# A change to a kernel

A Trainium2 kernel in raw Bass. Each change is traced through the code before it is run; then its result is given, and at the end why.

## The inputs

From the reference program:

~~~python
D_MODEL = 1024
BATCH = 1
SEQ = 512
DEPTH = 1
DEC_BATCH = 8
DEC_SEQ = 1
PAST_LEN = 2048
PAGE_SIZE = 128
H_A = 4
DK_A = 128
DV_A = 128
W_QK_A = H_A * DK_A
W_V_A = H_A * DV_A
C_CONV = 2 * W_QK_A + W_V_A
CONV_W = 4
CHUNK = 64
H_B = 8
HD_B = 64
W_B = H_B * HD_B
MOBA_BLOCK = 256
MOBA_TOPK = 3
Q_BLOCK = 64
ROPE_THETA = 500000.0
ROT_DIM = HD_B // 4
D_FF = 4 * D_MODEL
EPS = 1e-6
SPLIT_SIZES = (C_CONV, W_V_A, H_A, H_A, W_B, W_B, W_B, D_MODEL, D_MODEL)
N_IN = C_CONV + W_V_A + 2 * H_A + 3 * W_B + 2 * D_MODEL
F32 = jnp.float32
kernel_name = 'hybrid_gated_delta_moba_step'
_drawn_inputs = setup_inputs
def setup_inputs(seed: int = 0) -> dict:
    key = jax.random.key(seed)
    keys = jax.random.split(key, 20)
    n_pages = PAST_LEN // PAGE_SIZE
    n_pool = (DEC_BATCH * n_pages * 5) // 4
    def normal(k, shape, scale):
        return jax.random.normal(k, shape, F32) * scale
    def gain(k, shape):
        return 1.0 + normal(k, shape, 0.02)
    perm = jax.random.permutation(keys[4], n_pool)
    page_table = perm[:DEC_BATCH * n_pages].reshape(DEC_BATCH, n_pages).astype(jnp.int32)
    dt = jnp.exp(jax.random.uniform(keys[9], (DEPTH, H_A), F32, math.log(1e-3), math.log(1e-1)))
    return {
        'x_prompt': normal(keys[0], (BATCH, SEQ, D_MODEL), 1.0),
        'x_sample': normal(keys[1], (DEC_BATCH, DEC_SEQ, D_MODEL), 1.0),
        'cache_k': normal(keys[2], (DEPTH, n_pool, PAGE_SIZE, H_B, HD_B), 1.0),
        'cache_v': normal(keys[3], (DEPTH, n_pool, PAGE_SIZE, H_B, HD_B), 1.0),
        'page_table': page_table,
        'state_delta': normal(keys[5], (DEPTH, DEC_BATCH, H_A, DK_A, DV_A), 0.05),
        'state_conv': normal(keys[6], (DEPTH, DEC_BATCH, CONV_W - 1, C_CONV), 1.0),
        'norm1_w': gain(keys[7], (DEPTH, D_MODEL)),
        'w_in': normal(keys[8], (DEPTH, D_MODEL, N_IN), D_MODEL ** -0.5),
        'conv_w': normal(keys[10], (DEPTH, CONV_W, C_CONV), CONV_W ** -0.5),
        'a_log': jnp.log(jax.random.uniform(keys[11], (DEPTH, H_A), F32, 1.0, 16.0)),
        'dt_bias': dt + jnp.log(-jnp.expm1(-dt)),
        'delta_norm_w': gain(keys[12], (DEPTH, DV_A)),
        'w_proj_a': normal(keys[13], (DEPTH, W_V_A, D_MODEL), W_V_A ** -0.5),
        'w_proj_b': normal(keys[14], (DEPTH, W_B, D_MODEL), W_B ** -0.5),
        'w_out': normal(keys[15], (DEPTH, D_MODEL, D_MODEL), D_MODEL ** -0.5),
        'norm2_w': gain(keys[16], (DEPTH, D_MODEL)),
        'w_up': normal(keys[17], (DEPTH, D_MODEL, D_FF), D_MODEL ** -0.5),
        'w_down': normal(keys[18], (DEPTH, D_FF, D_MODEL), D_FF ** -0.5),
        'norm_f_w': gain(keys[19], (D_MODEL,)),
    }
def setup_inputs(seed=0):
    import zlib
    import numpy as np
    out = dict(_drawn_inputs(seed))
    spreads = {}
    factors = {'delta_norm_w': 65.478,
     'norm2_w': 9.353,
     'norm_f_w': 23.397,
     'cache_k': 4.447,
     'cache_v': 4.073}
    for name, (base, spread) in spreads.items():
        noise = np.random.default_rng([zlib.crc32(name.encode()), seed]).standard_normal(out[name].shape)
        drawn = base * np.exp(spread * noise) if base else spread * noise
        out[name] = jnp.asarray(drawn.astype(out[name].dtype))
    for name, factor in factors.items():
        out[name] = (out[name] * factor).astype(out[name].dtype)
    return out
~~~

## The kernel

This version passes the check below. Parts that the changes do not touch are left out, as marked.

~~~python
from contextlib import ExitStack
import numpy as np
import concourse.bass as bass
from concourse import mybir
ALU = mybir.AluOpType
ACT = mybir.ActivationFunctionType
AX = mybir.AxisListType
F32 = mybir.dt.float32
F32R = mybir.dt.float32r
I32 = mybir.dt.int32
U8 = mybir.dt.uint8
P = 128
DM = 1024
SEQ = 512
NS = 8
NT = SEQ + NS
# ... lines 17 to 23 left out
HB, DB = 8, 64
# ... lines 25 to 31 left out
BIG = 1e30
CHUNK = 128
NCH = SEQ // CHUNK
NORM_AT, TURN_AT = 0, 2
NA = HB * SEQ // P
# ... lines 37 to 40 left out
          + [("k", j, C_K + P * j) for j in range(4)] + [("v", j, C_V + P * j) for j in range(4)]
          + [("c", j, P * j) for j in range(12)] + [("z", j, C_Z + P * j) for j in range(4)])
N1 = len(UNITS1)
U_GATE = N1
U_MERGE = U_GATE + 16
# ... lines 46 to 52 stand in the diff
LEVELS = 7
TILES = (4, 0, 1, 2, 3)
SPLIT_ORDER = (0, 2, 1, 3, 4, 6, 5, 7)
STAGES = (["sums", "decays", "turn", "products", "start"]
          + [f"{part}{lv}" for lv in range(1, LEVELS) for part in ("left", "right")]
# ... lines 58 to 81 left out
def delta_fill():
# ... lines 83 to 86 left out
    for i, at in enumerate(quarters):
        fill[at].append(("gate", 5 + i))
    for name, at in (("sm_prep", 2), ("sm_bcast", 4), ("sm_bc", 4), ("sm_turn", 8), ("sm_delta", 9), ("sm_osq", 10), ("sm_osum", 12),
                     ("sm_oms", 13), ("sel_turn", 15), ("sel_red", 16), ("sel2_turn", 17), ("select", 18), ("bias", 20),
# ... lines 91 to 93 left out
    for u, at in ((3, 3), (4, 6), (5, 14), (6, 19), (7, 30), (8, 47), (9, 60)):
        fill[at].insert(0, ("low", u))
# ... lines 96 to 102 left out
        at = 24 + 13 * r // 5 + (r == 24)
# ... lines 104 to 108 left out
    return fill
R_N1, R_N2, R_CW, R_DN, R_NF, R_N = 0, 8, 16, 64, 65, 73
def constants():
    i = np.arange(P)
    c = np.zeros((P, K_N), np.float32)
# ... lines 114 to 120 stand in the diff
    pos = np.full((5, P), PAST, np.float32)
    pos[:4] = np.arange(SEQ).reshape(4, P)
    ang = pos.T[:, :, None] * inv
# ... lines 124 to 136 stand in the diff
    def __call__(self, ins):
        self.n = self.n + 1
        ins.then_inc(self.sem, 1)
        self.eng.wait_ge(self.sem, self.n)
def hybrid_step(nc, const_f, const_m, x_prompt, x_sample, cache_k, cache_v, page_table, state_delta, state_conv,
# ... lines 142 to 149 left out
    with ExitStack() as ctx:
        pos = [16512]
        def at(name, shape, dt=F32, offset=None):
            size = int(np.prod(shape[1:])) * (1 if dt == U8 else 4)
            if offset is None:
                offset = pos[0]
                pos[0] += (size + 31) // 32 * 32
            return nc.alloc_sbuf_tensor_at(name, shape, dt, offset=offset)
# ... lines 158 to 165 left out
        ht_at = pos[0]
        ht = at("ht", [P, KT, NT])
        gate_a = at("gate_a", [P, 8, NT], F32, ht_at)
        prob = at("prob", [P, 2, 512], F32, ht_at)
        probt = at("probt", [P, 2, 512], F32, ht_at + 4096)
# ... lines 171 to 177 stand in the diff
        dtb = at("dtb", [P, HA])
        ss = at("ss", [P, 8])
        rstd = at("rstd", [P, 8])
        ba = at("ba", [P, 5, 8])
# ... lines 182 to 194 left out
        nbias = at("nbias", [P, 3])
# ... lines 196 to 233 left out
        mtqk = at("mtqk", [P, 4, 2 * WB], F32, r2 + 16640)
        junk = at("junk", [P, DM], F32, r2 + 16640)
        xn = at("xn", [P, 2, NT], F32, r2 + 16640 + 4096)
        r1 = pos[0]
# ... lines 238 to 244 stand in the diff
        xin = at("xin", [P, 5, DM], F32, r1 + 28672)
        wr = at("wr", [R_N, P], F32, r1 + 28672 + 20480)
        yn = at("yn", [P, 5, DM], F32, r1 + 28672 + 20480 + 512)
        state = at("state", [P, NS * HA, DA], F32, r2)
        dbc = at("dbc", [P, DA, NS * HA], F32, r2 + 16640)
        zs = at("zs", [P, 4, NT], F32, r1 + 53248)
        mts = at("mts", [NS, 3 * WB], F32, r1 + 53248)
        mq = at("mq", [P, 2, NT], F32, r1 + 77952)
        scr = at("scr", [3 * NS, CC], F32, r1 + 70144)
        rtmp = at("rtmp", [P, 2, SEQ], F32, r1 + 28672)
        otmp = at("otmp", [NS, WB], F32, r1 + 32768)
        qt = at("qt", [P, 4, SEQ], F32, r1 + 61568)
        kt = at("kt", [P, 4, SEQ], F32, r1 + 69760)
        d0 = r1 + 61568
        qgt = at("qgt", [P, 2, HA, P], F32, d0)
        Dm = at("Dm", [P, 2, HA, P], F32, d0 + 4096)
        Em = at("Em", [P, 2, HA, P], F32, d0 + 8192)
        An = at("An", [P, 2, HA, P], F32, d0 + 12288)
# ... lines 263 to 268 left out
        mh = at("mh", [P, KT, NT], F32R, r1)
        ml = at("ml", [P, KT, NT], F32R, r1 + 16640)
        sga = at("sga", [P, NT], F32, r1 + 53248)
        sgb = at("sgb", [P, NT], F32, r1 + 55328)
        mx_ = at("mx_", [P, NT], F32, r1 + 57408)
        sqh = at("sqh", [P, 2, NT], F32, r1 + 33280)
        ssum = at("ssum", [P, NT], F32, r1 + 37440)
        rel = at("rel", [P, 2, NT], F32, r1 + 39520)
        uu = at("uu", [P, 2, NT], F32, r1 + 43680)
        ys = at("ys", [NS, DM], F32, r1 + 61568)
        assert r1 + 82208 <= 229376, r1 + 82208
        ps = ctx.enter_context(nc.psum_tensor("ps", [P, 8 * 512], F32))
        def bank(b, n=512, rows=P):
            return ps[0:rows, b * 512:b * 512 + n]
        def unit_ps(b):
            return ps[:, b * 1024 + 256:b * 1024 + 256 + NT]
        ident, ones = cf[:, K_ID:K_ID + P], cf[:, K_ONE:K_ONE + P]
# ... lines 286 to 289 left out
        (c_landed, x_landed0, x_landed1, x_landed2, x_landed3, x_landed4, pt_landed, st_landed, stored, stored_kv,
         stored_cs, ht_kept, ht_landed, id_landed, wr_landed, qb_kept, qb_landed, qb_rest) = [sem(n) for n in (
            "c_landed", "x_landed0", "x_landed1", "x_landed2", "x_landed3", "x_landed4", "pt_landed", "st_landed",
# ... lines 293 to 299 left out
        names = """x_squares eps_set x_roots y_ready y_turned ht_turned ht_out xn_ready xh_out xl_out mq_turned mt_out mts_out vn_out rope_k
            k_prod k_red tap_out conv_out th_out silu_out tm_turned tm_out qk_turned qk_out att_sums att_max att_exp pt_turned
            pt_out att_pv onb_h_out onb_l_out sel_turned pv_done sq_out sq_red gb_sums
            dec_in dec_n dec_t gl_out q_scaled qg_scaled k_scaled k_ready q_turned qt_out qg_turned
            qgt_out ktr_turned kt_out kk_sums an_ready qk_sums qkt_ready eye_in d_ready e_turned e_out lv_q0 lv_q1 lv_q_out0 lv_q_out1
# ... lines 305 to 308 left out
        S = {n: sem(n) for n in names}
# ... lines 310 to 373 left out
        def score_bank(n, cols=512):
            return bank(4 + n % 2, cols)
# ... lines 376 to 393 left out
        def _(sp):
            sp.dma_start(cf[:, 0:P], const_f[:, 0:P]).then_inc(id_landed, 16)
            sp.dma_start(xin[0:NS, 4, :], xs).then_inc(x_landed[4], 16)
            for t in range(4):
                sp.dma_start(xin[:, t, :], xp[t * P:(t + 1) * P, :]).then_inc(x_landed[t], 16)
# ... lines 399 to 405 stand in the diff
            load_unit(sp, 2)
            load_unit(sp, 3)
            sp.dma_start(pt[:], page_table.rearrange("b n -> (b n)").rearrange("(o n) -> o n", o=1)).then_inc(pt_landed, 16)
            sp.dma_start(sc_sample[0, :, 0:2, :], state_conv[0, :, 1:3, :]).then_inc(stored, 16)
            sp.wait_ge(pt_landed, 16)
# ... lines 411 to 521 left out
        def _(g):
            g.wait_ge(qb_landed, 16)
            link = Link(g, g_own)
            rope = cf[:, K_ROPE:K_PAGE].rearrange("p (t c) -> p t c", t=5)
# ... lines 526 to 566 left out
            def new_row_factors():
                g.wait_ge(*done("sm_eg"))
                g.wait_ge(*done("gate_ready"))
                eye3 = bc(cf[0:NS, K_ID:K_ID + NS].rearrange("r (b o) -> r b o", o=1), [NS, NS, HA])
# ... lines 571 to 578 left out
            def upper_decays(c):
# ... lines 580 to 583 left out
                g.tensor_tensor(qkt[:, p], An[:, p], bc(cf[:, K_TRI:K_TRI + P].rearrange("p (o t) -> p o t", o=1), [P, HA, P]),
# ... lines 585 to 657 left out
        def _(act):
# ... lines 659 to 667 left out
            for i, t in enumerate(TILES):
                n = P if t < 4 else NS
                act.wait_ge(x_landed[t], 16)
                A(junk[0:n, :], xin[0:n, t, :], ACT.Square, scale=DM ** -0.5, accum_out=ss[0:n, t:t + 1])\
                    .then_inc(S["x_squares"], 1)
                act.wait_ge(S["x_squares"], i + 1)
                A(rstd[0:n, t:t + 1], ss[0:n, t:t + 1], ACT.Sqrt, bias=eps[0:n]).then_inc(S["x_roots"], 1)
            act.wait_ge(S["xn_ready"], 1)
            A(xh[:, :, SEQ:NT], xn[:, 0, 0:KT * NS].rearrange("p (k b) -> p k b", k=KT), ACT.Copy)\
                .then_inc(S["xh_out"], 1)
            split_high(act, 0)
            for half in range(2):
                act.wait_ge(S["y_turned"], 3 + 2 * half)
                for i, k in enumerate(SPLIT_ORDER):
                    act.wait_ge(S["xl_out"], KT * half + max(i, 1))
                    A(token_half(xh[:, k], half), turned_half(k, half), ACT.Copy,
                      scale=fw[:, R_N1 + k:R_N1 + k + 1]).then_inc(S["xh_out"], 1)
# ... lines 685 to 705 left out
            def head_out(n):
                act.wait_ge(S["qk_turned"], n + 1)
                A((qt if n < 4 else kt)[:, n % 4], bank(7), ACT.Copy, scale=ATT_SCALE if n < 4 else 1.0)\
                    .then_inc(S["qk_out"], 1)
            for u, (kind, j, _) in enumerate(UNITS1[:U_C]):
# ... lines 711 to 721 left out
                if kind in "qkv":
# ... lines 723 to 726 left out
                    if kind == "v":
                        act.wait_ge(unit_out, u + 1)
                        A(vnew_s[:, j], mq[:, m % 2, SEQ:NT], ACT.Copy).then_inc(S["vn_out"], 1)
# ... lines 730 to 735 left out
                if u == 7:
                    act.wait_ge(*done("ba_out"))
                    A(beta[:], ba[:, :, 0:HA], ACT.Tanh, scale=0.5).then_inc(*did("sig_out"))
                    link(A(alog[:], alog[:], ACT.Exp))
                    act.wait_ge(*done("sp_in"))
                    link(A(gt[:], gt[:], ACT.Exp, scale=-1.0))
                    A(gt[:], gt[:], ACT.Ln, bias=1.0).then_inc(*did("sp_out"))
                if U_TURN <= u:
                    head_out(u - U_TURN + u // 12)
                if u == 12:
                    split_high(act, 14)
                    act.wait_ge(*done("gc_out"))
                    A(egc[:], gc[:], ACT.Exp).then_inc(*did("egc_out"))
            def conv_taps(m):
# ... lines 750 to 752 left out
                A(cvr[:, m % 2], woven_ps(m)[:, 0:SEQ], ACT.Copy, scale=fw[:, R_CW + 36 + m:R_CW + 37 + m])\
                    .then_inc(S["tap_out"], 1)
                A(tail[:, m], woven_ps(m)[:, SEQ - 3:NT], ACT.Copy).then_inc(unit_out, 1)
            def conv_tanh(m):
                act.wait_ge(S["conv_out"], m + 1)
                act.wait_ge(unit_out, U_C + m + 1)
                A(woven_ps(m)[:, 0:SEQ], cvr[:, m % 2], ACT.Tanh).then_inc(S["th_out"], 1)
            def z_tanh(m):
                act.wait_ge(unit_done, U_C + m + 1)
                A(zs[:, m - NC12], woven_ps(m), ACT.Tanh, scale=0.5).then_inc(unit_out, 1)
# ... lines 763 to 767 left out
                A(probt[:, n % 2, 0:M], bank(6, M), ACT.Copy).then_inc(S["pt_out"], 1)
            def exp_scores(n):
                N = (n // HB + 1) * P
                if n == 0:
                    act.wait_ge(ht_kept, 16)
# ... lines 773 to 779 stand in the diff
                if c == 0:
                    act.wait_ge(stored_kv, 64)
                A(onb_h[:, :, c * P:(c + 1) * P], turn_bank.rearrange("p (t c) -> p t c", t=4),
                  ACT.Copy).then_inc(S["onb_h_out"], 1)
            turned_out(11)
            head_out(7)
            exp_scores(0)
            for n in range(NA):
# ... lines 788 to 809 left out
                if n == 24:
                    A(eg8[:], gg[0:NS, 4, :], ACT.Exp).then_inc(*did("sm_eg"))
# ... lines 812 to 834 left out
            A(bank(4, 64), bank(4, 64), ACT.Sqrt, bias=eps[:])
            act.wait_ge(S["sq_red"], NCH)
            A(qks[:], qks[:], ACT.Sqrt, bias=eps[:]).then_inc(*did("ssr_out"))
            A(ss[:, 0:1], eps[:], ACT.Tanh)
            act.wait_ge(S["k_scaled"], 1)
            for i, scaled in ((0, "q_scaled"), (1, "k_scaled")):
                for h in range(HA):
                    part = tm[:, 1, i * 512 + h * DA:i * 512 + (h + 1) * DA]
                    last = A(part, part, ACT.Copy, scale=qks[:, 1, HA * i + h:HA * i + h + 1])
# ... lines 844 to 847 left out
            def gate(n):
# ... lines 849 to 854 left out
                A((gate_a if n < 8 else gate_b)[:, n % 8], gate_ps(n), ACT.Tanh, scale=0.5).then_inc(S["gate_out"], 1)
# ... lines 856 to 860 left out
            def decays(c):
                p, X = c % 2, by_head(slot_banks(c % 2)[0])
# ... lines 863 to 865 left out
                A(glx[:, c, 0:HA], X[:, :, P - 1], ACT.Exp).then_inc(S["dec_in"], 1)
                for h in range(HA):
                    last = A(An[:, p, h], X[:, h], ACT.Abs, scale=-1.0, bias=gc[:, c, h:h + 1])
                last.then_inc(S["dec_in"], 1)
                act.wait_ge(S["dec_in"], 2 * c + 2)
                A(An[:, p], An[:, p], ACT.Exp, scale=-1.0).then_inc(S["dec_n"], 1)
                act.wait_ge(S["dec_n"], c + 1)
                A(glx[:, c, HA:], An[:, p, :, P - 1], ACT.Copy).then_inc(S["gl_out"], 1)
                if c < 2:
                    act.wait_ge(S["q_scaled"], c + 1)
                    for h in range(HA):
                        last = A(sq_[p][:, h], tm[:, c, h * DA:(h + 1) * DA], ACT.Copy, scale=egc[:, c, h:h + 1])
                    last.then_inc(S["qg_scaled"], 1)
            filled = delta_fill()
            for i, (stage, c) in enumerate(delta_order()):
                p, rep = c % 2, c // 2
                lv = int(stage[-1]) if stage[-1].isdigit() else 0
                n_lv = (LEVELS - 1) * rep + lv
                X, Y = (by_head(b) for b in slot_banks(p))
# ... lines 885 to 887 left out
                elif stage == "turn":
                    act.wait_ge(S["q_turned"], c + 1)
                    A(Dm[:, p], X, ACT.Copy).then_inc(S["qt_out"], 1)
                    act.wait_ge(S["ktr_turned"], c + 1)
                    A(Em[:, p], Y, ACT.Copy).then_inc(S["kt_out"], 1)
                elif stage == "products":
                    act.wait_ge(S["qk_sums"], c + 1)
                    A(Dm[:, p], bc(ident.rearrange("p (o t) -> p o t", o=1), [P, HA, P]), ACT.Copy).then_inc(S["eye_in"], 1)
                elif stage == "start":
                    act.wait_ge(S["e_turned"], c + 1)
                    A(Em[:, p], Y, ACT.Copy).then_inc(S["e_out"], 1)
                    act.wait_ge(S["qg_turned"], c + 1)
                    A(qgt[:, p], X, ACT.Copy).then_inc(S["qgt_out"], 1)
                elif stage.startswith("left"):
                    if lv > 1:
                        act.wait_ge(S[f"lv_d{p}"], (LEVELS - 2) * rep + lv - 1)
                        if lv < LEVELS - 1:
                            A(Dm[:, p], Y, ACT.Copy).then_inc(S[f"lv_d_out{p}"], 1)
                        else:
                            A(Dm[0:64, p, :, 0:64], Y[0:64, :, 0:64], ACT.Copy).then_inc(S[f"lv_d_out{p}"], 1)
                    act.wait_ge(S[f"lv_q{p}"], n_lv)
                    if lv < LEVELS - 1:
                        A(sq_[p][:], X, ACT.Copy).then_inc(S[f"lv_q_out{p}"], 1)
                    else:
                        A(sq_[p][0:64, :, 64:P], X[0:64, :, 64:P], ACT.Copy).then_inc(S[f"lv_q_out{p}"], 1)
                elif stage == "inverse_k":
                    act.wait_ge(S["wt_sums"], c + 1)
                    A(Dm[:, p], X, ACT.Copy).then_inc(S["wt_out"], 1)
                elif stage == "new_v":
                    act.wait_ge(S["vn_sums"], c + 1)
                    A(An[:, p], Y, ACT.Copy).then_inc(S["vn_new"], 1)
                elif stage == "new_state":
# ... lines 920 to 922 left out
                    A(sq_[p][:], Y, ACT.Square).then_inc(S["osq_out"], 1)
# ... lines 924 to 926 left out
                elif stage == "keep_out":
# ... lines 928 to 930 left out
                    A(ona_h[:, :, c * P:(c + 1) * P], An[:, p], ACT.Copy).then_inc(S["ona_h_out"], 1)
                    if c == 0:
                        A(ss[:, 0:1], eps[:], ACT.Tanh)
                for what, k in filled[i]:
# ... lines 935 to 946 left out
                    elif what == "sm_oh":
                        act.wait_ge(*done("sm_on"))
                        A(ona_h[:, :, SEQ:NT], sn[:].rearrange("p (h b) -> p h b", h=HA), ACT.Copy).then_inc(*did("sm_oh"))
                    elif what == "lg_exp":
                        act.wait_ge(*done("lg_biased"))
                        A(lg[:], lg[:], ACT.Exp, scale=ATT_SCALE).then_inc(*did("lg_exp"))
                        A(own[:], own[:], ACT.Exp, scale=ATT_SCALE).then_inc(*did("own_exp"))
# ... lines 954 to 967 left out
            A(onb_h[:, :, SEQ:NT], s4[:, 0:32].rearrange("p (c b) -> p c b", c=4), ACT.Copy).then_inc(*did("os_h"))
            gate(15)
            for j in range(8):
                split_high(act, U_MERGE + j + 2)
                act.wait_ge(S["mix_ready"], j + 1)
                A(mh[:, j], mx_[:], ACT.Copy, scale=0.5).then_inc(S["mh_out"], 1)
            for j in range(8):
# ... lines 975 to 979 left out
                A(xh[:, j], ht[:, j], ACT.Copy, scale=fw[:, R_N2 + j:R_N2 + j + 1]).then_inc(S["hx_h"], 1)
            def mlp(g, last=False):
                for i in range(16):
# ... lines 983 to 992 left out
                    if last and i >= 8:
# ... lines 994 to 1004 left out
                        A(hw[:, j], ht[:, j], ACT.Copy, scale=fw[:, R_NF + j:R_NF + j + 1]).then_inc(S["hw_out"], 1)
# ... lines 1006 to 1012 left out
            A(rstd[:, 0:4], ps[:, 1024:1028], ACT.Sqrt, bias=eps[:], scale=1.0 / DM).then_inc(S["yf_root"], 1)
            A(rstd[0:NS, 4:5], ps[0:NS, 1028:1029], ACT.Sqrt, bias=eps[0:NS], scale=1.0 / DM).then_inc(S["yf_root"], 1)
            act.wait_ge(S["yf_inv"], 1)
            for i, (t, turned, first) in enumerate(((0, 2, 0), (2, 4, 1024))):
                act.wait_ge(S["yt_turned"], turned)
                A(yy[:, t], ps[:, first:first + DM], ACT.Copy, scale=rstd[:, t:t + 1]).then_inc(S["y_act"], 1)
# ... lines 1019 to 1021 left out
        def _(v):
# ... lines 1023 to 1043 left out
            TT(xl[:, :, SEQ:NT], xn[:, 0, 0:KT * NS].rearrange("p (k b) -> p k b", k=KT),
               xh[:, :, SEQ:NT].bitcast(F32), ALU.subtract).then_inc(S["xl_out"], 1)
# ... lines 1046 to 1060 left out
            v.wait_ge(c_landed, 16 * 5)
            v.tensor_copy(cm[:], cmf[:]).then_inc(*did("masks_out"))
            def reduce_keys(n0, n):
                for i in range(n0, n0 + n):
                    b, r = divmod(i, 8)
                    v.wait_ge(S["k_prod"], i + 1)
                    v.tensor_reduce(lg[:, b, :, 2 * r:2 * r + 2].rearrange("p h g -> p g h"),
                                    ring[:, i % 4].rearrange("p g (h d) -> p g h d", d=DB), AX.X, ALU.add)\
                        .then_inc(S["k_red"], 1)
            rope = cf[:, K_ROPE:K_PAGE].rearrange("p (t c) -> p t c", t=5)
# ... lines 1071 to 1090 left out
            def conv(m):
# ... lines 1092 to 1095 left out
                for back in (1, 2, 3):
                    ins = STT(c[:, back:SEQ], x[:, 0:SEQ - back], w[3 - back], c[:, back:SEQ], ALU.mult, ALU.add)
# ... lines 1098 to 1101 left out
            def conv_silu(m):
                v.wait_ge(S["th_out"], m + 1)
                v.wait_ge(S["conv_out"], m + 1)
                STT(cvr[:, m % 2], woven_ps(m)[:, 0:SEQ], 1.0, cvr[:, m % 2], ALU.add, ALU.mult)\
# ... lines 1106 to 1154 left out
                if q_t:
                    v.wait_ge(S["att_turned"], q_t)
                v.wait_ge(S["att_pv"], HB * (q_t + 1))
                TT(att_n[:].rearrange("p (h d) -> p h d", h=HB), rows_bank.rearrange("p (h d) -> p h d", h=HB),
                   bc(rrs[:].rearrange("p (h o) -> p h o", o=1), [P, HB, DB]), ALU.mult).then_inc(S["att_norm"], 1)
# ... lines 1160 to 1170 stand in the diff
            for n in range(NA):
                q_t, h = divmod(n, HB)
                m = (n - 1) // 2
                if n + 1 < NA:
                    maxima(n + 1)
# ... lines 1176 to 1183 left out
                if n == 0:
                    v.wait_ge(S["rope_k"], 4)
                    v.tensor_reduce(own[:], otmp[:].rearrange("b (h d) -> b h d", d=DB), AX.X, ALU.add)\
# ... lines 1187 to 1192 left out
                if n >= 25 and n % 2:
                    c = (n - 25) // 2
                    v.wait_ge(S["sq_out"], c + 1)
                    v.tensor_reduce(qks[:, c], sqc[:], AX.X, ALU.add).then_inc(S["sq_red"], 1)
# ... lines 1197 to 1243 left out
            def new_gated():
# ... lines 1245 to 1247 left out
                STT(sn[:].rearrange("p (h b) -> p h b", h=HA), so[:].rearrange("p (b h) -> p h b", h=HA),
                    fw[:, R_DN:R_DN + 1], zs[:, :, SEQ:NT], ALU.mult, ALU.mult).then_inc(*did("sm_on"))
            def new_low():
                v.wait_ge(*done("sm_oh"))
                TT(ona_l[:, :, SEQ:NT], sn[:].rearrange("p (h b) -> p h b", h=HA), ona_h[:, :, SEQ:NT].bitcast(F32),
                   ALU.subtract).then_inc(*did("sm_onl"))
            def reduce_pages():
                for half in range(2):
                    v.wait_ge(S["sel_turned"], half + 1)
                    src = bank(6 + half).rearrange("p (b l) -> p b l", b=4)
                    link(v.tensor_reduce(s1[:, 4 * half:4 * half + 4], src, AX.X, ALU.max))
                    ins = v.tensor_reduce(s1[:, 8 + 4 * half:12 + 4 * half], src, AX.X, ALU.add)
# ... lines 1260 to 1263 left out
            def select_blocks():
# ... lines 1265 to 1278 left out
                before = bc(cf[0:NS, K_LT8:K_LT8 + 64].rearrange("b (o n) -> b o n", o=1), [NS, HB, 64])
# ... lines 1280 to 1282 left out
                link(v.tensor_reduce(sel[:], gcmp[:].rearrange("b (n m) -> b n m", m=NBLK), AX.X, ALU.add))
                link(TS(sel[:], sel[:], TOPK - 0.5, None, ALU.is_lt))
                link(TS(sel[:], sel[:], BIG, -BIG, ALU.mult, ALU.add))
                link(TT(blk[:, 0, :], blk[:, 0, :], sel[:], ALU.add))
                link(v.tensor_reduce(s2[0:NS, 0:HB], blk[:, 0, :].rearrange("b (h n) -> b h n", h=HB), AX.X, ALU.max))
# ... lines 1288 to 1296 left out
            def sum_rows():
                v.wait_ge(*done("lg_exp"))
                link(v.tensor_reduce(s1[:], lg[:].rearrange("p b h g -> p (b h) g"), AX.X, ALU.add))
                v.wait_ge(*done("own_exp"))
                TT(s2[0:NS, :].rearrange("r (b h) -> r b h", b=NS),
                   bc(own[:].rearrange("r (o h) -> r o h", o=1), [NS, NS, HB]),
                   bc(cf[0:NS, K_ID:K_ID + NS].rearrange("r (b o) -> r b o", o=1), [NS, NS, HB]), ALU.mult).then_inc(*did("row_sums"))
# ... lines 1304 to 1309 left out
            def rows(ap):
                return bc(ap.rearrange("p (o c) -> p o c", o=1), [P, HA, P])
            def head4(ap):
                return ap.rearrange("p (h d) -> p h d", h=HA)
            page_rows = cf[:, K_PAGE:K_PAGE + HB]
            def keep_values(b):
                pick = cf[:, K_PICK + b % 4:K_PICK + b % 4 + 1]
# ... lines 1317 to 1333 left out
            for i, (stage, c) in enumerate(delta_order()):
                p, rep = c % 2, c // 2
                lv = int(stage[-1]) if stage[-1].isdigit() else 0
                n_lv = (LEVELS - 1) * rep + lv
                q, k = (head4(tm[:, c, i * 512:(i + 1) * 512]) for i in range(2))
                X, Y = (head4(x) for x in slot_banks(p))
# ... lines 1340 to 1342 left out
                elif stage == "products":
# ... lines 1344 to 1346 left out
                    for h in range(HA):
                        ins = STT(An[:, p, h], Y[:, h], nbeta[:, c, h:h + 1], An[:, p, h],
                                  ALU.mult, ALU.mult)
                    ins.then_inc(S["an_ready"], 1)
                    v.wait_ge(S["qk_sums"], c + 1)
# ... lines 1352 to 1358 stand in the diff
                    if lv == 1:
                        v.wait_ge(S["e_out"], c + 1)
# ... lines 1361 to 1367 stand in the diff
                    v.wait_ge(S["s_sums"], c + 1)
                    if c == 0:
                        v.tensor_copy(st[:, 1], X).then_inc(S["s_out"], 1)
                    else:
                        v.wait_ge(S["s_out"], c)
                        v.wait_ge(S["gl_out"], c + 1)
                        v.wait_ge(S["o_sums"], c)
                        for h in range(HA):
                            ins = STT(st[:, (c + 1) % 2, h], st[:, c % 2, h], glx[:, c, h:h + 1],
                                      X[:, h], ALU.mult, ALU.add)
                        ins.then_inc(S["s_out"], 1)
                elif stage == "normalise":
                    v.wait_ge(S["osq_out"], c + 1)
                    link(v.tensor_reduce(on_st[:, p], sq_[p][:], AX.X, ALU.add))
# ... lines 1382 to 1385 left out
                elif stage == "keep_out":
                    v.wait_ge(S["on_turned"], c + 1)
                    for h in range(HA):
                        ins = STT(An[:, p, h], Y[:, h], fw[:, R_DN:R_DN + 1],
# ... lines 1390 to 1392 left out
                    TT(ona_l[:, :, c * P:(c + 1) * P], An[:, p], ona_h[:, :, c * P:(c + 1) * P].bitcast(F32),
                       ALU.subtract).then_inc(S["ona_l_out"], 1)
                for what, n in filled[i]:
                    if what == "key":
                        reduce_keys(KEYS_BEFORE + n, 1)
                    elif what == "low":
# ... lines 1399 to 1445 left out
            TT(onb_l[:, :, SEQ:NT], s4[:, 0:32].rearrange("p (c b) -> p c b", c=4), onb_h[:, :, SEQ:NT].bitcast(F32),
# ... lines 1447 to 1537 left out
        def _(pe):
# ... lines 1539 to 1544 left out
            for i, t in enumerate(TILES):
# ... lines 1546 to 1549 left out
                for k in range(KT):
                    col = NS * k if t == 4 else 2048 * (1 - t // 2) + 256 * k + P * (t % 2)
                    last = tr(ps[:, col:col + n], yn[0:n, t, k * P:(k + 1) * P], cf[0:n, K_ID:K_ID + n])
                last.then_inc(S["y_turned"], 1)
                if t == 4:
                    pe.wait_ge(wr_landed, 16 * 5)
                    tr(ps[:, 1024:1024 + R_N], wr[:], cf[0:R_N, K_ID:K_ID + R_N]).then_inc(*did("fw_turned"))
            def turn_raw(i):
# ... lines 1558 to 1563 left out
                for k in range(4):
                    last = tr(bank(7)[:, k * P:k * P + n], xin[0:n, t, (4 * part + k) * P:(4 * part + k + 1) * P],
                              cf[0:n, K_ID:K_ID + n])
                last.then_inc(S["ht_turned"], 1)
            def first_unit():
# ... lines 1569 to 1578 left out
                pe.wait_ge(c_landed, 16 * 5)
                for t in range(12):
                    last = tr(bank(5)[:, t * 24:(t + 1) * 24], scr[:, t * P:(t + 1) * P], cf[0:24, K_ID:K_ID + 24])
                last.then_inc(*did("scr_turned"))
            def turn_moba(m):
# ... lines 1584 to 1592 left out
                tr(bank(6, P, NS), mq[:, m % 2, SEQ:NT], ident).then_inc(S["mq_turned"], 1)
# ... lines 1594 to 1599 left out
            def sum_gates():
                pe.wait_ge(S["qk_out"], 4)
                pe.wait_ge(*done("gate_ready"))
                mm(bank(7, NCH * HA), cf[:, K_TRI:K_TRI + P], gg[:, 0:NCH].rearrange("p c h -> p (c h)"), start=True,
# ... lines 1604 to 1613 left out
            for u, (kind, j, _) in enumerate(UNITS1[:U_C]):
# ... lines 1615 to 1630 left out
                if u == 5:
                    pe.wait_ge(unit_out, 5)
                    pe.wait_ge(S["ht_out"], 10)
                    for t in range(5):
                        n = P if t < 4 else NS
                        last = tr(bank(7)[0:n, 8 * t:8 * t + 8], baf[:, t * P:t * P + n], cf[0:8, K_ID:K_ID + 8])
# ... lines 1637 to 1667 left out
            def scores(n):
                q_t, h = divmod(n, HB)
                r, N = slice(64 * (h % 2), 64 * (h % 2) + 64), (q_t + 1) * P
                mm(score_bank(n, N), qt[r, h // 2, q_t * P:(q_t + 1) * P], kt[r, h // 2, 0:N], start=True, stop=True)\
# ... lines 1672 to 1678 left out
            def turn_probs(n):
# ... lines 1680 to 1688 left out
                for t in range(n // HB + 1):
                    last = tr(bank(6)[:, t * P:(t + 1) * P], prob[:, n % 2, t * P:(t + 1) * P], ident)
# ... lines 1691 to 1739 left out
            def turn_tail(k):
                pe.wait_ge(*done(f"tail_out{k - 1}" if k else "sm_dlt"))
                for t in range(4):
                    last = tr(bank(6, rows=3 + NS)[:, t * P:(t + 1) * P], tail[:, 4 * k + t, :], ident)
                last.then_inc(*did(f"tail_turned{k}"))
            def spread_factors():
                pe.wait_ge(S["att_norm"], 4)
                pe.wait_ge(S["bd_out"], 4)
                mm(bank(7, 64), cf[0:NS, K_ONE:K_ONE + P], bd64[:], start=True, stop=True, skip_group_check=True)
# ... lines 1749 to 1794 left out
            def sum_weights():
                pe.wait_ge(*done("row_sums"))
                mm(bank(7, 64), ones, s1[:], start=True, stop=False, skip_group_check=True)
                mm(bank(7, 64), cf[0:NS, K_ONE:K_ONE + P], s2[0:NS, :], start=False, stop=True, skip_group_check=True)
                mm(bank(7, 128)[:, 64:128], cf[0:NS, K_ONE:K_ONE + P], s2[0:NS, :], start=True, stop=True,
                   skip_group_check=True).then_inc(*did("den_sums"))
            def turn_values(q):
# ... lines 1802 to 1804 left out
                for c in range(4):
                    last = mm(bank(7)[:, 16 * q + 4 * c:16 * q + 4 * c + 4], vb[:, c * P:(c + 1) * P],
                              cf[:, K_PICK:K_PICK + 4], start=True, stop=True, skip_group_check=True)
# ... lines 1808 to 1828 left out
            def blocks(lv):
                n = 64 if lv == LEVELS - 2 else 32
                return [slice(a, a + n) for a in range(0, P, n)]
            def diagonal_blocks(lv, out, left, right):
                for h in range(HA):
                    for a in blocks(lv):
# ... lines 1835 to 1842 left out
            for i, (stage, c) in enumerate(delta_order()):
                p, rep = c % 2, c // 2
                lv = int(stage[-1]) if stage[-1].isdigit() else 0
                n_lv = (LEVELS - 1) * rep + lv
                X, Y = slot_banks(p)
                def part(i):
                    return [tm[:, c, i * 512 + h * P:i * 512 + (h + 1) * P] for h in range(HA)]
                if stage == "sums":
# ... lines 1851 to 1856 left out
                    heads(X, [(lambda h: bc(gg[:, c, h:h + 1], [P, P]), lambda h: cf[:, K_TRI:K_TRI + P])])\
                        .then_inc(S["gb_sums"], 1)
                elif stage == "turn":
                    pe.wait_ge(S["q_scaled"], c + 1)
                    pe.wait_ge(S["dec_in"], 2 * c + 2)
                    turn_heads(X, part(0)).then_inc(S["q_turned"], 1)
# ... lines 1863 to 1865 left out
                    turn_heads(Y, part(1)).then_inc(S["ktr_turned"], 1)
                elif stage == "products":
                    pe.wait_ge(S["kt_out"], c + 1)
                    heads(Y, [(lambda h: Em[:, p, h], lambda h: Em[:, p, h])]).then_inc(S["kk_sums"], 1)
                    heads(X, [(lambda h: Em[:, p, h], lambda h: Dm[:, p, h])]).then_inc(S["qk_sums"], 1)
                elif stage == "start":
                    pe.wait_ge(S["d_ready"], c + 1)
                    turn_heads(Y, [Dm[:, p, h] for h in range(HA)]).then_inc(S["e_turned"], 1)
                    pe.wait_ge(S["qg_scaled"], c + 1)
                    pe.wait_ge(S["qkt_ready"], c + 1)
                    turn_heads(X, [sq_[p][:, h] for h in range(HA)]).then_inc(S["qg_turned"], 1)
                elif stage.startswith("left"):
                    if lv == 1:
                        pe.wait_ge(S["e_out"], c + 1)
                        pe.wait_ge(S["qgt_out"], c + 1)
                    else:
                        pe.wait_ge(S[f"lv_e_out{p}"], n_lv - 1)
                        n = P if lv < LEVELS - 1 else 64
                        for h in range(HA):
                            last = tr(Y[0:n, h * P:h * P + n], Em[0:n, p, h, 0:n], ident[0:n, 0:n])
                        last.then_inc(S[f"lv_d{p}"], 1)
                    if lv < LEVELS - 1:
                        diagonal_blocks(lv, X, An[:, p], Em[:, p]).then_inc(S[f"lv_q{p}"], 1)
                    else:
                        for h in range(HA):
                            last = mm(X[0:64, h * P + 64:(h + 1) * P], An[64:P, p, h, 0:64], Em[64:P, p, h, 64:P],
                                      start=True, stop=True, skip_group_check=True)
                        last.then_inc(S[f"lv_q{p}"], 1)
                elif stage.startswith("right"):
                    pe.wait_ge(S[f"lv_q_out{p}"], n_lv)
                    if lv > 1:
                        pe.wait_ge(S[f"lv_d_out{p}"], (LEVELS - 2) * rep + lv - 1)
                    if lv < LEVELS - 1:
                        diagonal_blocks(lv, Y, Dm[:, p], sq_[p][:]).then_inc(S[f"lv_e{p}"], 1)
                    else:
                        for h in range(HA):
                            last = mm(Y[0:64, h * P + 64:(h + 1) * P], Dm[0:64, p, h, 0:64], sq_[p][0:64, h, 64:P],
                                      start=True, stop=True, skip_group_check=True)
                        last.then_inc(S[f"lv_e{p}"], 1)
                elif stage == "inverse_k":
                    pe.wait_ge(S[f"lv_e_out{p}"], (LEVELS - 1) * (rep + 1))
# ... lines 1907 to 1917 left out
                elif stage == "new_state":
                    pe.wait_ge(S["vn_new"], c + 1)
                    heads(X, [(lambda h: tm[:, c, h * P:(h + 1) * P], lambda h: An[:, p, h])]).then_inc(S["s_sums"], 1)
# ... lines 1921 to 1923 left out
                elif stage == "turn_out":
                    pe.wait_ge(S["on_ready"], c + 1)
                    turn_heads(Y, [sq_[p][:, h] for h in range(HA)]).then_inc(S["on_turned"], 1)
# ... lines 1927 to 2039 left out
def kernel(**inputs):
# ... lines 2041 to 2043 left out
    const_f, const_m = constants()
# ... lines 2045 to 2055 left out
~~~

## The check

Each version is built for the chip and then run in the instruction-level simulator with its race detector on. The run must end, and the outputs must be finite and agree with the reference within bounds. A version can fail by a data race, a semaphore race, a deadlock, NaN or inf, wrong values, a read of memory that it has not written, or a refusal by the build. The simulator fills memory that was never written with NaN and refuses most reads of bytes that still belong to an earlier tile.

## Change 1, to the kernel above

~~~diff
--- before.py
+++ after.py
@@ -46,7 +46,7 @@
 U_OUT = U_MERGE + 8
 U_MLP = U_OUT + 8
 NU = U_MLP + 64
-K_ID, K_ONE, K_TRI, K_CAUS, K_LT8, K_ROPE = 0, 128, 256, 384, 512, 576
+K_ID, K_ONE, K_TRI, K_PAST, K_LT8, K_ROPE = 0, 128, 256, 384, 896, 960
 K_PAGE = K_ROPE + 5 * ROT
 K_PICK = K_PAGE + HB
 K_N = K_PICK + 4
@@ -114,7 +114,7 @@
     c[:, K_ID:K_ID + P] = np.eye(P)
     c[:, K_ONE:K_ONE + P] = 1.0
     c[:, K_TRI:K_TRI + P] = i[:, None] <= i[None, :]
-    c[:, K_CAUS:K_CAUS + P] = np.where(i[None, :] <= i[:, None], 0.0, -BIG)
+    c[:, K_PAST + SEQ - P:K_PAST + SEQ] = np.where(i[None, :] <= i[:, None], 0.0, -BIG)
     n = np.arange(8)
     c[:, K_LT8:K_LT8 + 64] = (n[None, :] < n[:, None]).reshape(1, 64)
     inv = np.exp(np.arange(HALF, dtype=np.float32) * np.float32(-2.0 * np.log(500000.0) / ROT))
@@ -124,13 +124,12 @@
     c[:, K_ROPE:K_PAGE] = np.concatenate([np.cos(ang), np.sin(ang)], -1).reshape(P, 5 * ROT)
     c[:, K_PAGE:K_PICK] = (i // 4 % HB)[:, None] == np.arange(HB)[None, :]
     c[:, K_PICK:] = ((i % 4) ^ (i // 32))[:, None] == np.arange(4)[None, :]
-    m = np.zeros((P, 2, LEVELS, P), np.float32)
-    for lv in range(LEVELS):
+    m = np.zeros((P, LEVELS - 1, P), np.float32)
+    for lv in range(LEVELS - 1):
         s = 1 << lv
         low = ((i[:, None] // s) % 2 == 1) & (i[None, :] // s == i[:, None] // s - 1)
-        m[:, 0, lv] = low
-        m[:, 1, lv] = low.T
-    return c, m.reshape(P, 2 * LEVELS * P)
+        m[:, lv] = low.T if lv else low
+    return c, m.reshape(P, (LEVELS - 1) * P)
 class Link:
     def __init__(self, eng, sem):
         self.eng, self.sem, self.n = eng, sem, 0
@@ -171,7 +170,7 @@
         cvr = at("cvr", [P, 2, SEQ], F32, ht_at + 8192)
         att_n = at("att_n", [P, WB], F32, ht_at + 14592)
         cf = at("cf", [P, K_N])
-        cm = at("cm", [P, 2, LEVELS, P], U8)
+        cm = at("cm", [P, LEVELS - 1, P], U8)
         fw = at("fw", [P, R_N])
         pt = at("pt", [1, P], I32)
         alog = at("alog", [P, HA])
@@ -238,7 +237,7 @@
         ring = at("ring", [P, 4, 2, WB], F32, r1)
         lg = at("lg", [P, NS, HB, NPAGE], F32, r1 + 16384)
         mtv = at("mtv", [P, 4, WB], F32, r1 + 20480)
-        cmf = at("cmf", [P, 2, LEVELS, P], F32, r1 + 20480)
+        cmf = at("cmf", [P, LEVELS - 1, P], F32, r1 + 20480)
         sq_ = [at("sqb0", [P, HA, DA], F32, r1 + 20480), at("sqb1", [P, HA, DA], F32, r1 + 26624)]
         st = at("st", [P, 2, HA, DA], F32, r1 + 22528)
         tm = at("tm", [P, NCH, CC], F32, r1 + 28672)
@@ -399,7 +398,7 @@
             load_unit(sp, 0)
             load_unit(sp, 1)
             sp.dma_start(cf[:, P:], const_f[:, P:]).then_inc(c_landed, 16)
-            sp.dma_start(cmf[:], const_m.rearrange("p (a l c) -> p a l c", a=2, l=LEVELS)).then_inc(c_landed, 16)
+            sp.dma_start(cmf[:], const_m.rearrange("p (l c) -> p l c", l=LEVELS - 1)).then_inc(c_landed, 16)
             sp.dma_start(alog[:], bc(a_log, [P, HA])).then_inc(c_landed, 16)
             sp.dma_start(dtb[:], bc(dt_bias, [P, HA])).then_inc(c_landed, 16)
             sp.dma_start(scr[:], state_conv[0].rearrange("b i c -> (b i) c")).then_inc(c_landed, 16)
@@ -773,7 +772,7 @@
                 act.wait_ge(S["att_max"], n + 1)
                 if n >= 2:
                     act.wait_ge(S["pt_turned"], n - 1)
-                A(prob[:, n % 2, 0:N], score_bank(n, N), ACT.Exp, bias=nbias[:, n % 3:n % 3 + 1],
+                A(prob[:, n % 2, 0:N], score_bank(n, N), ACT.Exp, scale=-1.0, bias=nbias[:, n % 3:n % 3 + 1],
                   accum_out=rs[:, n:n + 1]).then_inc(S["att_exp"], 1)
             def attention_high(c):
                 act.wait_ge(S["att_turned"], c + 1)
@@ -1160,11 +1159,10 @@
             def maxima(n):
                 N = (n // HB + 1) * P
                 v.wait_ge(S["att_sums"], n + 1)
-                link(TT(score_bank(n)[:, N - P:N], score_bank(n)[:, N - P:N], cf[:, K_CAUS:K_CAUS + P], ALU.add))
                 if n >= 3:
                     v.wait_ge(S["att_exp"], n - 2)
-                v.tensor_reduce(nbias[:, n % 3:n % 3 + 1], score_bank(n, N), AX.X, ALU.max, negate=True)\
-                    .then_inc(S["att_max"], 1)
+                v.tensor_tensor_reduce(score_bank(n, N), score_bank(n, N), cf[:, K_PAST + SEQ - N:K_PAST + SEQ], -1.0, BIG,
+                                       ALU.add, ALU.min, nbias[:, n % 3:n % 3 + 1]).then_inc(S["att_max"], 1)
             maxima(0)
             reduce_keys(n_red, 1)
             n_red += 1
@@ -1352,7 +1350,7 @@
                     TT(qkt[:, p], X, qkt[:, p], ALU.mult).then_inc(S["qkt_ready"], 1)
                     v.wait_ge(S["eye_in"], c + 1)
                     v.wait_ge(S["an_ready"], c + 1)
-                    v.copy_predicated(Dm[:, p], rows(cm[:, 0, 0]), An[:, p]).then_inc(S["d_ready"], 1)
+                    v.copy_predicated(Dm[:, p], rows(cm[:, 0]), An[:, p]).then_inc(S["d_ready"], 1)
                 elif stage.startswith("right"):
                     if p and lv == LEVELS - 1:
                         scaled_out(c - 1)
@@ -1361,7 +1359,7 @@
                         v.wait_ge(S["e_turned"], c + 1)
                     v.wait_ge(S[f"lv_e{p}"], n_lv)
                     if lv < LEVELS - 1:
-                        v.copy_predicated(Em[:, p], rows(cm[:, 1, lv]), Y).then_inc(S[f"lv_e_out{p}"], 1)
+                        v.copy_predicated(Em[:, p], rows(cm[:, lv]), Y).then_inc(S[f"lv_e_out{p}"], 1)
                     else:
                         v.tensor_copy(Em[0:64, p, :, 64:P], Y[0:64, :, 64:P]).then_inc(S[f"lv_e_out{p}"], 1)
                 elif stage == "new_state":
~~~

### Trace

1. The diff, hunk by hunk.
 - The constant offsets change: K_CAUS becomes K_PAST = 384, K_LT8 moves 512→896 and K_ROPE 576→960.
 - `constants()` writes the causal block at K_PAST + SEQ - P.
 - The mask array becomes `[P, LEVELS - 1, P]`, with `low` at level 0 and `low.T` above.
 - `cm` (U8) and `cmf` (F32) lose the `2` dimension and one level.
 - The mask DMA uses a new rearrange.
 - `exp_scores` adds `scale=-1.0`.
 - `maxima` loses the linked add and the negated max, and gains one `tensor_tensor_reduce` over PSUM bank 4 or 5, writing `nbias`.
 - Two `copy_predicated` calls index `cm[:, 0]` and `cm[:, lv]`.

2. Constant columns. K_PAST spans 384 to 896, which is 512 columns. The causal block is at 384 + 512 - 128 = 768, so columns 768:896. Columns 384:768 keep the `np.zeros` value. K_LT8 takes 896:960 (64 columns), so K_ROPE = 960 leaves no gap and no overlap. The causal block is P wide and ends exactly at 896. K_PAGE, K_PICK and K_N follow by sums. The printed readers use the names (`K_LT8:K_LT8 + 64`, `K_ROPE:K_PAGE`, `K_PAGE + HB`, `K_PICK + 4`). No printed line of the new version still names K_CAUS.

3. Who fills the zero columns on chip? `sp.dma_start(cf[:, P:], const_f[:, P:])` carries all columns from 128 to K_N, zeros included. Its increment is one of five on `c_landed` before `v.wait_ge(c_landed, 16 * 5)`: cf, cmf, alog, dtb, scr. Those five DMAs stay five, and VectorE waits for 80 before `masks_out`, ahead of `maxima` on the same queue. `cf` has its own slot and no printed alias. The read is of landed bytes.

4. Space. cf grows by 384 columns × 4 = 1536 bytes per partition. cm goes from 2·7·128 = 1792 to 6·128 = 768 bytes, a drop of 1024. Net growth is 512 bytes before `r1`. The sum that gives r1 has left-out terms, so the `assert r1 + 82208 <= 229376` cannot be evaluated; the growth is small. cmf shrinks from 7168 to 3072 bytes at r1 + 20480, within its old footprint, so its aliases gain no new overlap.

5. Masks. Before, the printed users read [0, 0] and [1, lv] with lv from 1 to 5, because `if lv < LEVELS - 1` excludes 6. After: m[:, 0] = `low` for s = 1, which is old [0, 0]. m[:, 1] = `low.T` for s = 2, which is old [1, 1]. m[:, 5] = `low.T` for s = 32, which is old [1, 5]. Index 5 is the last of 6. Does level 6 need a mask? It takes `v.tensor_copy(Em[0:64, p, :, 64:P], ...)`, so it does not. `"p (l c) -> p l c", l=6` on 768 columns gives c = 128, matching cmf. `v.tensor_copy(cm[:], cmf[:])` has equal shapes. `rows(cm[:, 0])` receives [P, 128] as before.

6. `maxima`, slices by hand. n = 0: N = 128, bank 4 columns 0:128, mask cf[:, 768:896], purely causal. n = 8: q_t = 1, N = 256, mask cf[:, 640:896]: 128 zeros and then the causal block. n = 31: N = 512, bank 5, mask cf[:, 384:896]: 384 zeros and the causal block. Shapes agree, and the causal part covers N - P:N as the removed add did. bank(4 + n % 2, N) stays inside one 2 KiB bank.

7. Operand legality. The new instruction has one PSUM tensor input and one SBUF tensor input. The Trainium skill's PSUM page allows at most one PSUM tensor input for VectorE and requires 4-byte writes; output and input are fp32. Its two-SBUF-input quadrant hazard does not apply, since only one input is in SBUF. Output and in0 are the same access pattern, read and written element for element.

8. Arithmetic. The positional arguments are `-1.0, BIG, ALU.add, ALU.min, nbias`. The question is what -1.0 scales. If it scales the result of op0, the bank holds -(s + mask) and the accumulator starts at BIG, giving nbias = min(-(s + mask)) = -max(s + mask), the old value. If it scaled only the first input, masked entries would be -s - 1e30, the minimum would be about -1e30 and the values would be ruined. The printed code does not define the builder's operand order, and the Trainium skill does not say. The other edited line settles the intended reading: `ACT.Exp, scale=-1.0, bias=nbias` expects the negated scores in the bank. Under it, exp(-(-(s + mask)) + nbias) = exp(s + mask - max).

9. Extreme values. A masked entry is -(s - 1e30) = 1e30 in fp32. Row 0 at n = 0 has one unmasked column, so min picks -s there, well below BIG. The exponent argument for masked entries is -1e30, whose exp is 0, as before; no inf arises because 1e30 is below the fp32 limit. Adding 0.0 leaves the other scores unchanged, and negation is exact. The bias is still applied after scale, as the skill's ScalarE page states `func(scale * in + bias)`. `accum_out=rs` receives the same sums.

10. Ordering. Removed with the add is one `link` increment-and-wait. Link counts its own calls in `self.n`, so later waits on that semaphore renumber themselves. The link also made the add complete before the reduce read the bank; a single instruction no longer has that dependency. Kept are `att_sums` n + 1 before the bank is read, `att_exp` n - 2 for n ≥ 3, and `att_max` incremented once per n on the new instruction.

11. Is nbias reuse safe? At n = 3 slot 0 is rewritten; `att_exp` ≥ 1 means exp 0 has read it. At n = 31, slot 1 was used by n = 28, and `att_exp` ≥ 29 covers it. Does ScalarE read the bank before the write finishes? `act.wait_ge(S["att_max"], n + 1)` follows the instruction that writes both bank and nbias, so both are complete. The PE rewrite of the same bank at n + 2 was ordered behind the exponential of n or behind lines not printed; VectorE's access still ends at the `att_max` increment, so the exponential remains the last reader. The write now covers N columns of the bank rather than the last 128, but the same bank was already wholly read by the old reduction.

12. Weighing. Layout, masks, slices, semaphores and the sign algebra close. The riskiest new access is the in-place `tensor_tensor_reduce` with min accumulation into `nbias`. The `att_sums` wait before it, the `att_exp` wait for n ≥ 3 and the `att_max` wait on ScalarE close its ordering; the reading of its operands rests on the paired `scale=-1.0`. Remaining exposure is a refusal of that instruction or wrong values from its scale. The forecast is a pass.

Verdict before the run: it passes the check (chance of passing: 79 in 100).

### Result

The version passed the check. It also gave the right result on a Trainium2 chip.

## Why change 1 passed

A near version produced NaN or inf:

~~~text
NonfiniteError: dt.float32@ps_set+2048:[[4096, 128], [1, 128]]_acted has 8128 nonfinite elements, 49.609375%
~~~

From that version to this one (the hunks that bear on the fault; 8 others are left out):

~~~diff
--- before.py
+++ after.py
@@ -774,5 +773,5 @@
                 if n >= 2:
                     act.wait_ge(S["pt_turned"], n - 1)
-                A(prob[:, n % 2, 0:N], score_bank(n, N), ACT.Exp, bias=nbias[:, n % 3:n % 3 + 1],
+                A(prob[:, n % 2, 0:N], score_bank(n, N), ACT.Exp, scale=-1.0, bias=nbias[:, n % 3:n % 3 + 1],
                   accum_out=rs[:, n:n + 1]).then_inc(S["att_exp"], 1)
             def attention_high(c):
@@ -1163,10 +1162,6 @@
                 if n >= 3:
                     v.wait_ge(S["att_exp"], n - 2)
-                if N == P:
-                    v.tensor_tensor_reduce(score_bank(n, N), score_bank(n, N), cf[:, K_CAUS:K_CAUS + P], -1.0, 3e38, ALU.add, ALU.min, nbias[:, n % 3:n % 3 + 1]).then_inc(S["att_max"], 1)
-                else:
-                    link(TT(score_bank(n)[:, N - P:N], score_bank(n)[:, N - P:N], cf[:, K_CAUS:K_CAUS + P], ALU.add))
-                    v.tensor_reduce(nbias[:, n % 3:n % 3 + 1], score_bank(n, N), AX.X, ALU.max, negate=True)\
-                    .then_inc(S["att_max"], 1)
+                v.tensor_tensor_reduce(score_bank(n, N), score_bank(n, N), cf[:, K_PAST + SEQ - N:K_PAST + SEQ], -1.0, BIG,
+                                       ALU.add, ALU.min, nbias[:, n % 3:n % 3 + 1]).then_inc(S["att_max"], 1)
             maxima(0)
             reduce_keys(n_red, 1)
~~~

The easiest place to break was the sign between the two engines. `tensor_tensor_reduce(..., -1.0, BIG, ALU.add, ALU.min, ...)` leaves the negated masked scores in the score bank and their minimum, which is minus the row maximum, in `nbias`. The line that keeps this right is `ACT.Exp, scale=-1.0, bias=nbias[...]`: the exponent is s + mask - max, at most 0, and a masked entry (about 1e30 in the bank) becomes exp of about -1e30, which is 0.

The near version already negated for `N == P` but kept `ACT.Exp` without `scale=-1.0`. A masked entry of about 1e30 then went into exp unnegated and overflowed to inf. The message fits by count: the tile is 128 by 128, and the entries above the diagonal are 128·127/2 = 8128, which is 49.609375% of 16384. The `+2048` in the name is likely a column offset, 4·512, the first column of bank 4, where `score_bank(0)` lies; the `_acted` suffix likely marks the activation's result.

The near version's 3e38 seed for min differs too, but the count matches the masked triangle exactly, so the missing negation explains the failure. That the passing run agrees with the reference also shows -1.0 scales the masked sum, not the score alone.

The trace in hindsight. The forecast was right. Steps 8 and 9 decided it: they paired the negated bank with `scale=-1.0` and followed the masked entry of 1e30 to exp 0. The result settles step 8's open doubt, what -1.0 multiplies, and the builder's acceptance of the instruction. Step 8 took that meaning from the paired edit, a guess at the time. Step 11's PE rewrite of a score bank, "or behind lines not printed", and step 4's r1 total rested on left-out lines; the pass shows neither failed in the simulator. The recounts hold: columns 768:896, mask levels 0 to 5, cf +1536 and cm -1024 bytes.

To carry over. When a fused VectorE reduce starts to leave negated, masked scores in the bank, check that the activation reading it negates them back through its scale, and follow a masked entry's sign into the exponential.
